# Dense feed-forward gate and up projections recast as a seven-product block scheme with the hidden state in DRAM, and the mixer output projection regrouped

A Trainium2 kernel in Tile, reviewed for correctness before it was run.

## The reference

~~~python
import jax, jax.numpy as jnp
from jax import lax
import numpy as np
D_MODEL = 1024
BATCH = 1
SEQ = 1024
DEPTH = 2
MLA_HEADS = 4
QK_NOPE = 128
QK_ROPE = 64
V_HEAD = 128
Q_RANK = 384
KV_RANK = 256
ROPE_THETA = 10000.0
Q_BLOCK = 128
HG_HEADS = 4
HG_KEY = 128
HG_VAL = 128
HG_CHUNK = 64
MLA_WIDTH = MLA_HEADS * V_HEAD
HG_WIDTH = HG_HEADS * HG_VAL
HG_FDIM = HG_HEADS * HG_KEY
MIX_WIDTH = MLA_WIDTH + HG_WIDTH
IN_COLS = Q_RANK + KV_RANK + QK_ROPE + 2 * HG_FDIM + 2 * HG_WIDTH
DENSE_FF = 2816
N_EXPERTS = 8
TOP_K = 2
EXPERT_FF = 3584
N_DENSE = (DEPTH + 1) // 2
N_MOE = DEPTH // 2
EPS = 1e-6
F_FLOOR = 1e-30
kernel_name = "hybrid_mla_hgrn2_moe_block"
F32 = jnp.float32
NEG_BIG = float(np.finfo(np.float32).min)
def _rmsnorm(x, gain):
    xf = x.astype(F32)
    y = xf * lax.rsqrt(jnp.mean(xf * xf, axis=-1, keepdims=True) + EPS)
    return (y * gain.astype(F32)).astype(x.dtype)
def _rope_tables(positions):
    inv = ROPE_THETA ** (-jnp.arange(0, QK_ROPE, 2, dtype=F32) / QK_ROPE)
    ang = positions.astype(F32)[..., None] * inv
    return jnp.cos(ang), jnp.sin(ang)
def _apply_rope(x, cos, sin):
    x1, x2 = jnp.split(x, 2, axis=-1)
    cos = cos.astype(x.dtype)
    sin = sin.astype(x.dtype)
    return jnp.concatenate([x1 * cos - x2 * sin, x1 * sin + x2 * cos], axis=-1)
def _mla(c_q, c_kv, k_pe, positions, q_a_norm, w_q_b, kv_a_norm, w_kv_b):
    B, S, _ = c_q.shape
    q = (_rmsnorm(c_q, q_a_norm) @ w_q_b).reshape(B, S, MLA_HEADS, QK_NOPE + QK_ROPE)
    q_nope, q_pe = q[..., :QK_NOPE], q[..., QK_NOPE:]
    cos, sin = _rope_tables(positions)
    q_pe = _apply_rope(q_pe, cos[:, :, None, :], sin[:, :, None, :])
    k_pe = _apply_rope(k_pe, cos, sin)
    kv = (_rmsnorm(c_kv, kv_a_norm) @ w_kv_b).reshape(B, S, MLA_HEADS, QK_NOPE + V_HEAD)
    k_nope, v = kv[..., :QK_NOPE], kv[..., QK_NOPE:]
    scale = (QK_NOPE + QK_ROPE) ** -0.5
    nb = S // Q_BLOCK
    qn_blk = (q_nope * scale).reshape(B, nb, Q_BLOCK, MLA_HEADS, QK_NOPE).transpose(1, 0, 2, 3, 4)
    qp_blk = (q_pe * scale).reshape(B, nb, Q_BLOCK, MLA_HEADS, QK_ROPE).transpose(1, 0, 2, 3, 4)
    starts = jnp.arange(nb, dtype=jnp.int32) * Q_BLOCK
    key_idx = jnp.arange(S, dtype=jnp.int32)
    def block(args):
        qn, qp, start = args
        s = jnp.einsum('bqhd,bkhd->bhqk', qn, k_nope, preferred_element_type=F32)
        s = s + jnp.einsum('bqhr,bkr->bhqk', qp, k_pe, preferred_element_type=F32)
        q_idx = start + jnp.arange(Q_BLOCK, dtype=jnp.int32)
        s = jnp.where(key_idx[None, :] <= q_idx[:, None], s, NEG_BIG)
        p = jax.nn.softmax(s, axis=-1).astype(v.dtype)
        return jnp.einsum('bhqk,bkhd->bqhd', p, v)
    o = lax.map(block, (qn_blk, qp_blk, starts))
    return o.transpose(1, 0, 2, 3, 4).reshape(B, S, MLA_WIDTH)
def _hgrn2(q_raw, f_raw, i_in, g_raw, lower_bound, out_norm):
    B, S, _ = q_raw.shape
    nc = S // HG_CHUNK
    q = jax.nn.silu(q_raw.astype(F32))
    z = f_raw.astype(F32)
    lb = lower_bound.astype(F32)
    f = lb + (1.0 - lb) * jax.nn.sigmoid(z)
    log_f = jnp.log(jnp.maximum(f, F_FLOOR))
    k = (1.0 - lb) * jax.nn.sigmoid(-z)
    def to_chunks(t, d):
        return t.reshape(B, nc, HG_CHUNK, HG_HEADS, d).transpose(1, 0, 3, 2, 4)
    qc = to_chunks(q, HG_KEY)
    kc = to_chunks(k, HG_KEY)
    lfc = to_chunks(log_f, HG_KEY)
    vc = to_chunks(i_in.astype(F32), HG_VAL)
    tri = jnp.tril(jnp.ones((HG_CHUNK, HG_CHUNK), dtype=bool))[:, :, None]
    def step(state, inp):
        qb, kb, vb, lfb = inp
        b = jnp.cumsum(lfb, axis=2)
        diff = b[:, :, :, None, :] - b[:, :, None, :, :]
        decay = jnp.where(tri, jnp.exp(jnp.where(tri, diff, 0.0)), 0.0)
        attn = jnp.einsum('bhtd,bhsd,bhtsd->bhts', qb, kb, decay)
        o = jnp.einsum('bhts,bhsv->bhtv', attn, vb) + jnp.einsum('bhtd,bhdv->bhtv', qb * jnp.exp(b), state)
        b_last = b[:, :, -1:, :]
        new_state = jnp.exp(b_last[:, :, 0, :])[..., None] * state + jnp.einsum('bhsd,bhsv->bhdv', kb * jnp.exp(b_last - b), vb)
        return new_state, o
    s0 = jnp.zeros((B, HG_HEADS, HG_KEY, HG_VAL), F32)
    _, o = lax.scan(step, s0, (qc, kc, vc, lfc))
    o = o.transpose(1, 0, 3, 2, 4).reshape(B, S, HG_HEADS, HG_VAL)
    o = _rmsnorm(o, out_norm) * jax.nn.silu(g_raw.astype(F32).reshape(B, S, HG_HEADS, HG_VAL))
    return o.reshape(B, S, HG_WIDTH)
def _swiglu(h, w_gate, w_up, w_down):
    return (jax.nn.silu(h @ w_gate) * (h @ w_up)) @ w_down
def _moe(h, w_router, w_gate, w_up, w_down):
    B, S, D = h.shape
    T = B * S
    xf = h.reshape(T, D)
    logits = jnp.einsum('td,de->te', xf, w_router, preferred_element_type=F32)
    top_logits, top_idx = lax.top_k(logits, TOP_K)
    gates = jax.nn.softmax(top_logits, axis=-1)
    flat_e = top_idx.reshape(-1)
    flat_tok = jnp.repeat(jnp.arange(T, dtype=jnp.int32), TOP_K)
    order = jnp.argsort(flat_e)
    tok_sorted = flat_tok[order]
    xs = xf[tok_sorted]
    group_sizes = jnp.bincount(flat_e, length=N_EXPERTS).astype(jnp.int32)
    hid = jax.nn.silu(lax.ragged_dot(xs, w_gate, group_sizes)) * lax.ragged_dot(xs, w_up, group_sizes)
    ys = lax.ragged_dot(hid, w_down, group_sizes)
    ys = ys * gates.reshape(-1)[order][:, None].astype(ys.dtype)
    out = jnp.zeros_like(xf).at[tok_sorted].add(ys)
    return out.reshape(B, S, D)
def _normal(key, shape, fan_in):
    return jax.random.normal(key, shape, F32) * (fan_in ** -0.5)
def _gain(key, shape):
    return 1.0 + 0.02 * jax.random.normal(key, shape, F32)
def setup_inputs(seed: int = 0) -> dict:
    key = jax.random.key(seed)
    ks = jax.random.split(key, 24)
    x = jax.random.normal(ks[0], (BATCH, SEQ, D_MODEL), F32)
    offset = jax.random.randint(ks[1], (BATCH, 1), 0, 4096, dtype=jnp.int32)
    positions = offset + jnp.arange(SEQ, dtype=jnp.int32)[None, :]
    return {
        "x": x,
        "positions": positions,
        "mix_norm": _gain(ks[2], (DEPTH, D_MODEL)),
        "w_in": _normal(ks[3], (DEPTH, D_MODEL, IN_COLS), D_MODEL),
        "q_a_norm": _gain(ks[4], (DEPTH, Q_RANK)),
        "w_q_b": _normal(ks[5], (DEPTH, Q_RANK, MLA_HEADS * (QK_NOPE + QK_ROPE)), Q_RANK),
        "kv_a_norm": _gain(ks[6], (DEPTH, KV_RANK)),
        "w_kv_b": _normal(ks[7], (DEPTH, KV_RANK, MLA_HEADS * (QK_NOPE + V_HEAD)), KV_RANK),
        "hg_lower_bounds": 0.5 * jax.random.normal(ks[8], (DEPTH, HG_FDIM), F32),
        "hg_out_norm": _gain(ks[9], (DEPTH, HG_VAL)),
        "w_out": _normal(ks[10], (DEPTH, MIX_WIDTH, D_MODEL), MIX_WIDTH),
        "ffn_norm": _gain(ks[11], (DEPTH, D_MODEL)),
        "dense_w_gate": _normal(ks[12], (N_DENSE, D_MODEL, DENSE_FF), D_MODEL),
        "dense_w_up": _normal(ks[13], (N_DENSE, D_MODEL, DENSE_FF), D_MODEL),
        "dense_w_down": _normal(ks[14], (N_DENSE, DENSE_FF, D_MODEL), DENSE_FF),
        "moe_router": _normal(ks[15], (N_MOE, D_MODEL, N_EXPERTS), D_MODEL),
        "moe_w_gate": _normal(ks[16], (N_MOE, N_EXPERTS, D_MODEL, EXPERT_FF), D_MODEL),
        "moe_w_up": _normal(ks[17], (N_MOE, N_EXPERTS, D_MODEL, EXPERT_FF), D_MODEL),
        "moe_w_down": _normal(ks[18], (N_MOE, N_EXPERTS, EXPERT_FF, D_MODEL), EXPERT_FF),
        "final_norm": _gain(ks[19], (D_MODEL,)),
    }
def reference(x, positions, mix_norm, w_in, q_a_norm, w_q_b, kv_a_norm, w_kv_b, hg_lower_bounds, hg_out_norm, w_out, ffn_norm, dense_w_gate, dense_w_up, dense_w_down, moe_router, moe_w_gate, moe_w_up, moe_w_down, final_norm):
    lb_p = jax.nn.softmax(hg_lower_bounds.astype(F32), axis=0)
    lower = jnp.cumsum(lb_p, axis=0) - lb_p[0:1]
    splits = np.cumsum([Q_RANK, KV_RANK, QK_ROPE, HG_FDIM, HG_FDIM, HG_WIDTH]).tolist()
    for l in range(DEPTH):
        h = _rmsnorm(x, mix_norm[l])
        proj = h @ w_in[l]
        c_q, c_kv, k_pe, hq, hf, hi, hg = jnp.split(proj, splits, axis=-1)
        a = _mla(c_q, c_kv, k_pe, positions, q_a_norm[l], w_q_b[l], kv_a_norm[l], w_kv_b[l])
        r = _hgrn2(hq, hf, hi, hg, lower[l], hg_out_norm[l]).astype(x.dtype)
        x = x + jnp.concatenate([a, r], axis=-1) @ w_out[l]
        h = _rmsnorm(x, ffn_norm[l])
        if l % 2 == 0:
            j = l // 2
            x = x + _swiglu(h, dense_w_gate[j], dense_w_up[j], dense_w_down[j])
        else:
            j = l // 2
            x = x + _moe(h, moe_router[j], moe_w_gate[j], moe_w_up[j], moe_w_down[j])
    return _rmsnorm(x, final_norm)
_drawn_inputs = setup_inputs
def setup_inputs(seed=0):
    import zlib
    import numpy as np
    out = dict(_drawn_inputs(seed))
    spreads = {}
    factors = {'q_a_norm': 5.109,
     'kv_a_norm': 4.375,
     'hg_out_norm': 2.769,
     'final_norm': 8.046,
     'hg_lower_bounds': 3.642}
    for name, (base, spread) in spreads.items():
        noise = np.random.default_rng([zlib.crc32(name.encode()), seed]).standard_normal(out[name].shape)
        drawn = base * np.exp(spread * noise) if base else spread * noise
        out[name] = __import__('jax').numpy.asarray(drawn.astype(out[name].dtype))
    for name, factor in factors.items():
        out[name] = (out[name] * factor).astype(out[name].dtype)
    return out
~~~

## The kernel before

This version passed the check below.

Parts that the change does not touch are left out, as marked.

~~~python
from contextlib import ExitStack
import concourse.bass as bass
import concourse.tile as tile
from concourse import mybir
from concourse.bass import ds
from concourse._compat import with_exitstack
F32 = mybir.dt.float32
F32R = mybir.dt.float32r
BF16 = mybir.dt.bfloat16
I32 = mybir.dt.int32
U8 = mybir.dt.uint8
AF = mybir.ActivationFunctionType
OP = mybir.AluOpType
AX = mybir.AxisListType
P = 128
D = 1024
T = 1024
NT = T // P
KD = D // P
H = 4
FF_DENSE = 2816
NE = 8
FF_EXP = 3584
EPS = 1e-6
NEG_BIG = -3.4028234663852886e38
SCALE = (128 + 64) ** -0.5
CAPS = (256, 352, 320, 304, 288, 272, 264, 256)
LEVELS_CAP = ((256, 296, 280, 272, 264, 256, 256, 256), (256, 328, 304, 288, 272, 264, 256, 256))
OVC = 256
NOV = 7
YB = tuple(sum(CAPS[:r]) for r in range(len(CAPS)))
OVB = sum(CAPS)
PADROWS = 384
ROPE_INV = (
# ... lines 35 to 43 left out
TWO_PI = 6.283185307179586
# ... lines 45 to 47 left out
PI_MAX = 3.1415925
MAGIC = 12582912.0
LEVELS = (64, 32, 16, 8, 4, 2, 1)
NFR = 34816
NFF = 17408
class Ring:
    def __init__(self, arena, off, size, n):
        self.arena, self.off, self.size, self.n, self.i = arena, off, size, n, 0
    def __call__(self, *shape):
        o = self.off + (self.i % self.n) * self.size
        self.i += 1
        return view(self.arena, o, *shape)
    @property
    def end(self):
        return self.off + self.size * self.n
def view(arena, off, *shape):
    n = 1
    for s in shape:
        n *= s
    v = arena[:, off:off + n]
    if len(shape) == 1:
        return v
    names = "abcd"[:len(shape)]
    sizes = {names[i]: shape[i] for i in range(1, len(shape))}
    return v.rearrange(f"p ({' '.join(names)}) -> p {' '.join(names)}", **sizes)
class Stop(Exception):
    pass
@with_exitstack
def kernel_body(
    ctx: ExitStack,
    tc: tile.TileContext,
    x, positions, mix_norm, w_in, q_a_norm, w_q_b, kv_a_norm, w_kv_b, hg_lower_bounds,
    hg_out_norm, w_out, ffn_norm, dense_w_gate, dense_w_up, dense_w_down, moe_router,
    moe_w_gate, moe_w_up, moe_w_down, final_norm, out,
    dbg=None, stop=None,
):
    nc = tc.nc
    x2 = x.rearrange("b s d -> (b s) d")
    out2 = out.rearrange("b s d -> (b s) d")
    const = ctx.enter_context(tc.tile_pool(name="const", bufs=1))
    s1p = ctx.enter_context(tc.tile_pool(name="s1p", bufs=4, space=bass.MemoryType.PSUM))
    s2p = ctx.enter_context(tc.tile_pool(name="s2p", bufs=2, space=bass.MemoryType.PSUM))
    dram = ctx.enter_context(tc.tile_pool(name="dram", bufs=1, space=bass.MemoryType.DRAM))
    FR = const.tile([P, NFR], F32R, name="fr_arena")
    FF = const.tile([P, NFF], F32, name="ff_arena")
    def S1():
        return s1p.tile([P, 512], F32, name="s1")
    def S2():
        return s2p.tile([P, 2, 512], F32, name="s2")
    xres = dram.tile([T, D], F32, name="xres")
    mixd = dram.tile([4, P, T], F32, name="mixd")
    tabd = dram.tile([P, T], F32, name="tabd")
    xs = dram.tile([2 * T + PADROWS, D], F32, name="xs")
    ys = dram.tile([OVB, D], F32, name="ys")
    yso = dram.tile([NOV * OVC + 1, D], F32, name="yso")
    def tap(name, src):
        if dbg is not None and name in dbg:
            nc.sync.dma_start(dbg[name], src)
    def at(name):
        if stop == name:
            raise Stop
    ident = const.tile([P, P], F32, name="ident")
    nc.gpsimd.memset(ident, 0.0)
    nc.gpsimd.affine_select(out=ident, in_=ident, pattern=[[-1, P]], compare_op=OP.not_equal,
                            fill=1.0, base=0, channel_multiplier=1)
    psum_m = const.tile([P, P], F32, name="psum_m")
    ident_b = const.tile([P, P], BF16, name="ident_b")
    maskpos = const.tile([P, P], BF16, name="maskpos")
    sm = const.tile([P, 64], F32, name="sm")
    lmask = const.tile([P, len(LEVELS), 2, 64], U8, name="lmask")
    o_q, o_kv, o_hg = sm[:, 0:1], sm[:, 1:2], sm[:, 2:3]
    mhalf = sm[:, 3:11]
    qag = sm[:, 11:17].rearrange("p (l b) -> p l b", l=2)
    kvag = sm[:, 17:21].rearrange("p (l b) -> p l b", l=2)
    hgon = sm[:, 21:23]
    lbr = sm[:, 23:31].rearrange("p (l b) -> p l b", l=2)
    low = sm[:, 31:39].rearrange("p (l b) -> p l b", l=2)
    oml = sm[:, 39:47].rearrange("p (l b) -> p l b", l=2)
    ltmp = sm[:, 47:59].rearrange("p (l b) -> p l b", l=3)
    nc.vector.memset(mhalf, -0.5)
    def mm3(ps, lh, ll, rh, rl, first, last):
        nc.tensor.matmul(ps, lh, rh, start=first, stop=False)
        nc.tensor.matmul(ps, lh, rl, start=False, stop=False)
        nc.tensor.matmul(ps, ll, rh, start=False, stop=last)
    def split(hi, lo, src):
        nc.scalar.activation(hi, src, AF.Copy)
        nc.vector.tensor_sub(lo, src, hi)
    def split_scaled(hi, lo, src, s):
        nc.scalar.activation(hi, src, AF.Copy, scale=s)
        nc.vector.scalar_tensor_tensor(lo, src, s, hi, op0=OP.mult, op1=OP.subtract)
    hT_h = view(FR, 0, KD, T)
    hT_l = view(FR, 8192, KD, T)
    XO = NFF - 8192
    xt = view(FF, XO, NT, D)
    def bcast_row(dst, src):
        nc.sync.dma_start(dst, bass.AP(tensor=src.tensor, offset=src.offset, ap=[[0, P], [1, D]]))
    def rs_of(dst, ss, mean):
        nc.vector.tensor_scalar(dst, ss, mean, EPS, op0=OP.mult, op1=OP.add)
        n = dst.shape[-1]
        nc.gpsimd.tensor_tensor(dst, dst, mhalf[:, 0:n], op=OP.pow)
    def norm_tile(h, xtile, gain, st):
        nc.scalar.activation(h, xtile, AF.Square, accum_out=st[:, 0:1])
        rs_of(st[:, 1:2], st[:, 0:1], 1.0 / D)
        nc.vector.scalar_tensor_tensor(h, xtile, st[:, 1:2], gain, op0=OP.mult, op1=OP.mult)
    def transpose_tile(h, i, halves=False):
        if halves:
            for k0 in (0, 4):
                pv = S1().rearrange("p (k t) -> p k t", t=P)
                for k in range(4):
                    nc.tensor.transpose(pv[:, k, :], h[:, (k0 + k) * P:(k0 + k + 1) * P], ident)
                split(hT_h[:, k0:k0 + 4, i * P:(i + 1) * P], hT_l[:, k0:k0 + 4, i * P:(i + 1) * P], pv)
            return
        ps = S2()
        pv = ps.rearrange("p a b -> p (a b)").rearrange("p (k t) -> p k t", t=P)
        for k in range(KD):
            nc.tensor.transpose(pv[:, k, :], h[:, k * P:(k + 1) * P], ident)
        split(hT_h[:, :, i * P:(i + 1) * P], hT_l[:, :, i * P:(i + 1) * P], pv)
    st_ring = Ring(const.tile([P, 48], F32, name="st"), 0, 2, 24)
    def setup_first():
# ... lines 167 to 177 left out
    def setup_rope():
        nc.vector.tensor_copy(psum_m, ident)
        nc.vector.tensor_add(psum_m[:, 0:64], psum_m[:, 0:64], ident[:, 64:128])
        nc.vector.tensor_copy(psum_m[:, 64:128], psum_m[:, 0:64])
        nc.vector.tensor_copy(ident_b, ident)
        ip = view(FF, 14336, T).bitcast(I32)
        ang = view(FF, 15360, T)
        nn = view(FF, 16384, T)
        row = view(FF, 16384, 2, P)
        for i, v in enumerate(ROPE_INV):
            nc.gpsimd.memset(row[0:1, 0, i:P:32], v)
        nc.gpsimd.memset(row[0:1, 1, 0:64], TWO_PI / 4)
# ... lines 190 to 192 left out
        nc.vector.memset(one1, 1.0)
        pc = S1()
        for i in range(2):
            nc.tensor.matmul(pc[:, i:i + 1], row[0:1, i, :], one1, start=True, stop=True)
        rcol = sm[:, 60:62]
        nc.vector.tensor_copy(rcol, pc[:, 0:2])
# ... lines 199 to 246 left out
    class Weights:
        def __init__(self, l):
            self.raw = Ring(FF, 0, 1024, 2)
            self.wr = Ring(FR, 28672, 1024, 6)
            self.wv = w_in[l].rearrange("(k p) c -> p k c", p=P)
            self.got = {}
        def load(self, c0, n=P):
            r = self.raw(KD, n)
            nc.sync.dma_start(r, self.wv[:, :, c0:c0 + n])
            self.got[c0] = r
        def parts(self, c0, pieces=((0, 0, P),)):
# ... lines 258 to 263 left out
            return wh, wl
    def proj(ps, ws, u, n=512):
        wh, wl = ws
        for o in range(0, 512, n):
# ... lines 268 to 272 left out
    def mixer_in(l, W, first):
# ... lines 274 to 286 left out
        rs4 = view(FF, 8192, 2, 2, 4)
        def latent(b, u, ws):
            g, gi = (0, b) if b < 3 else (1, b - 3)
            gain = qag[:, l, b:b + 1] if g == 0 else kvag[:, l, gi:gi + 1]
# ... lines 291 to 349 left out
        R = {}
# ... lines 351 to 355 left out
        HC = {"q": 704, "f": 1216, "v": 1728, "g": 2240}
# ... lines 357 to 382 left out
    def strided(v, off, dims):
        return bass.AP(tensor=v.tensor, offset=v.offset + off, ap=[v.ap[0]] + dims)
    def early(E, K, c):
        ev = E.rearrange("p m (g w c) -> p m g w c", w=2, c=c)
        for w in range(2):
# ... lines 388 to 392 left out
    def hgrn(h, f, K, Q, G, V, R):
        A = R["a"](NT, P)
# ... lines 395 to 404 left out
        for i, c in enumerate(reversed(LEVELS)):
# ... lines 406 to 408 left out
            E = R["e"](4, P)
# ... lines 410 to 476 left out
    rs4_ring = Ring(const.tile([P, 16], F32, name="rs4"), 0, 4, 4)
    MIXO = (3072, 5120, 7168, 8192)
    mixa = [view(FF, o, T) for o in MIXO]
    st4 = Ring(const.tile([P, 32], F32, name="st4"), 0, 4, 8)
    def attention(l, post):
# ... lines 482 to 484 left out
        PTO = {0: 14336, 1: 14336, 2: 28672, 3: 28672}
# ... lines 486 to 495 left out
        QK = {}
# ... lines 497 to 517 left out
        def proj_q(h, a):
            dh, dl = QK[h][2 * a:2 * a + 2]
            ps = S2()
            for u in range(2):
                us = slice(u * 512, (u + 1) * 512)
                for k in range(3):
                    mm3(ps[:, u, :], wqh[:, k, a * P:(a + 1) * P], wql[:, k, a * P:(a + 1) * P],
                        cq_h[:, k, us], cq_l[:, k, us], k == 0, k == 2)
                if a == 0:
                    split_scaled(dh[:, us], dl[:, us], ps[:, u, :], -SCALE)
                else:
                    t = tmp(512)
                    nc.vector.scalar_tensor_tensor(t, ps[:, u, :], -SCALE, tab[:, us],
                                                   op0=OP.mult, op1=OP.mult)
                    split(dh[:, us], dl[:, us], t)
        def proj_k(h):
            dh, dl = QK[h][4:6]
            ps = S2()
            for u in range(2):
                us = slice(u * 512, (u + 1) * 512)
                for k in range(2):
                    mm3(ps[:, u, :], wkh[:, k, :], wkl[:, k, :], ckv_h[:, k, us], ckv_l[:, k, us],
                        k == 0, k == 1)
                split(dh[:, us], dl[:, us], ps[:, u, :])
        PP = {}
        def scores(h, i):
            qn_h, qn_l, q2_h, q2_l, kn_h, kn_l = QK[h]
            W = (i + 1) * P
            ts = slice(i * P, (i + 1) * P)
            ps = S2()
            npc = 1 if W <= 512 else 2
            w = W // npc
            for c in range(npc):
                n = max(w, 256)
                cs = slice(c * w, c * w + n)
                mm3(ps[:, c, 0:n], qn_h[:, ts], qn_l[:, ts], kn_h[:, cs], kn_l[:, cs], True, False)
                if c == npc - 1:
                    ml, mr = (ident_b, maskpos) if i % 2 == 0 else (maskpos, ident_b)
                    nc.tensor.matmul(ps[:, c, w - P:w], ml, mr, start=False, stop=False)
                mm3(ps[:, c, 0:n], q2_h[:, ts], q2_l[:, ts], kp_h[:, cs], kp_l[:, cs], False, True)
            st = st4(4)
            sv = ps[:, 0:npc, 0:w]
            nc.vector.tensor_reduce(st[:, 0:1], sv, axis=AX.XY, op=OP.min)
            pt = view(FF, P_OFF[p_i[0] % 3], T)
            p_i[0] += 1
            nc.scalar.activation(pt[:, 0:W].rearrange("p (c w) -> p c w", c=npc), sv, AF.Exp,
                                 scale=-1.0, bias=st[:, 0:1], accum_out=st[:, 1:2])
            nc.vector.reciprocal(st[:, 2:3], st[:, 1:2])
            nc.vector.tensor_scalar(pt[:, 0:W], pt[:, 0:W], st[:, 2:3], None, op0=OP.mult)
            PP[h, i] = pt
        def ptv(pp, part):
            nj = 2 * pp + 2
            return view(FR, PTO[pp] + part * nj * 256, nj, 256)
        def turn(h, i):
            pp, pt = i // 2, PP.pop((h, i))
            pt_h, pt_l = ptv(pp, 0), ptv(pp, 1)
            cs = slice((i % 2) * P, (i % 2) * P + P)
            for j0 in range(0, i + 1, 4):
                j1 = min(j0 + 4, i + 1)
                ps = S1().rearrange("p (k t) -> p k t", t=P)
                for j in range(j0, j1):
                    nc.tensor.transpose(ps[:, j - j0, :], pt[:, j * P:(j + 1) * P], ident)
                split(pt_h[:, j0:j1, cs], pt_l[:, j0:j1, cs], ps[:, 0:j1 - j0, :])
        def values(h, pp):
            pt_h, pt_l = ptv(pp, 0), ptv(pp, 1)
            po = S1()
            nj = 2 * pp + 2
            vs = slice((h % 2) * P, (h % 2 + 1) * P)
            for j in range(nj):
                cs = slice(0, 256) if j < nj - 1 else slice(P, 256)
                mm3(po[:, cs], V_h[:, j, vs], V_l[:, j, vs], pt_h[:, j, cs], pt_l[:, j, cs],
                    j == 0, j == nj - 1)
            nc.scalar.activation(mixa[h][:, pp * 256:(pp + 1) * 256], po[:, 0:256], AF.Copy)
        ORDER = [i for pp in (1, 3, 0, 2) for i in (2 * pp, 2 * pp + 1)]
        seq = [(h, i) for h in range(H) for i in ORDER]
        load_v(0)
        load_qk(0)
        proj_v(0, 0)
        proj_v(0, 1)
        proj_q(0, 0)
        proj_k(0)
        proj_q(0, 1)
        todo = {15: [lambda: load_v(1)], 18: [lambda: proj_v(1, 0), lambda: proj_v(1, 1)]}
        for h in range(1, H):
            b0 = (h - 1) * 8
            for d, f in ((1, lambda h=h: load_qk(h)), (3, lambda h=h: proj_q(h, 0)),
                         (8, lambda h=h: proj_k(h)), (8, lambda h=h: proj_q(h, 1))):
                todo.setdefault(b0 + d, []).append(f)
        out_steps = mixer_out_steps(l, post)
        LAG = 1
        for n in range(len(seq) + LAG + 1):
            for f in todo.get(n, []):
                if n % 8 == 0:
                    f()
            if n < len(seq):
                scores(*seq[n])
            for f in todo.get(n, []):
                if n % 8:
                    f()
            m = n - LAG
            if 0 <= m < len(seq):
                turn(*seq[m])
            m -= 1
            if 0 <= m < len(seq) and seq[m][1] % 2 == 1:
                values(seq[m][0], seq[m][1] // 2)
            if n >= 26:
                for _ in range(2):
                    next(out_steps, None)
        at(f"att{l}")
        for _ in out_steps:
            pass
    def mixer_out_steps(l, post):
        raw = Ring(FF, 0, 1024, 3)
        src = x2 if l == 0 else xres
        tap(f"r{l}", mixd)
        first = True
        for n, blocks in enumerate(((4, 5), (6, 7), (0, 1), (2, 3))):
            wr = Ring(FR, (16384, 24576)[n % 2], 1024, 4)
            mr = Ring(FR, (20480, 28672)[n % 2], 1024, 4)
            W, M = [], []
            for b in blocks:
                r = raw(D)
                nc.sync.dma_start(r, w_out[l, b * P:(b + 1) * P, :])
                wh, wl = wr(D), wr(D)
                split(wh, wl, r)
                W.append((wh, wl))
                if b >= 4:
                    m = raw(T)
                    nc.sync.dma_start(m, mixd[b - 4])
                else:
                    m = mixa[b]
                mh, ml = mr(T), mr(T)
                split(mh, ml, m)
                M.append((mh, ml))
                yield
            if n == 3:
                post.begin()
            for i in ((3, 4, 5, 6, 7, 0, 1, 2) if n == 0 else range(NT)):
                if n == 0:
                    nc.sync.dma_start(xt[:, i, :], src[i * P:(i + 1) * P, :])
                for c in range(2):
                    ps = S1()
                    for j in range(2):
                        ts, cs = slice(i * P, (i + 1) * P), slice(c * 512, (c + 1) * 512)
                        mm3(ps, M[j][0][:, ts], M[j][1][:, ts], W[j][0][:, cs], W[j][1][:, cs],
                            j == 0, j == 1)
                    nc.vector.tensor_add(xt[:, i, cs], ps, xt[:, i, cs])
                    yield
                if n == 3:
                    post.tile(i)
        post.end()
    class Staged:
        def __init__(self, begin, first, second, extra=None):
            self.begin, self.first, self.second, self.extra = begin, first, second, extra
            self.late = []
        def tile(self, i):
            self.first(i)
            self.late.append(i)
            if len(self.late) > 2:
                self.second(self.late.pop(0))
            if self.extra is not None:
                self.extra(i)
        def end(self):
            while self.late:
                self.second(self.late.pop(0))
    def norms(gain_row, goff, hoff, extra=None, s1=NT):
        gain, hr, got = view(FF, goff, D), Ring(FF, hoff, D, 3), {}
        def first(i):
            got[i] = hr(D)
            norm_tile(got[i], xt[:, i, :], gain, st_ring(2))
        return Staged(lambda: bcast_row(gain, gain_row), first,
                      lambda i: transpose_tile(got.pop(i), i, i >= s1), extra)
    def ffn_dense(j, post):
        raw = Ring(FF, 0, 2048, 3)
        tmp = Ring(FF, 6144, 512, 4)
        hid = Ring(FR, 16384, 1024, 8)
        wr = Ring(FR, 24576, 1024, 10)
        wr.i = 6
        w_first = Ring(FR, 20480, 1024, 4)
        gv = dense_w_gate[j].rearrange("(k p) c -> p k c", p=P)
        uv = dense_w_up[j].rearrange("(k p) c -> p k c", p=P)
        dv = dense_w_down[j].rearrange("(f p) c -> p f c", p=P)
        for g in range(FF_DENSE // 256):
            rg, ru, rd = raw(KD, 256), raw(KD, 256), raw(2, D)
            nc.sync.dma_start(rg, gv[:, :, g * 256:(g + 1) * 256])
            nc.sync.dma_start(ru, uv[:, :, g * 256:(g + 1) * 256])
            nc.sync.dma_start(rd, dv[:, 2 * g:2 * g + 2, :])
            hids = []
            for f in range(2):
                fs = slice(f * P, (f + 1) * P)
                wgh, wgl, wuh, wul = ((w_first if g + f == 0 else wr)(KD, P) for _ in range(4))
                split(wgh, wgl, rg[:, :, fs])
                split(wuh, wul, ru[:, :, fs])
                hh, hl = hid(T), hid(T)
                hids.append((hh, hl))
                for u in range(2):
                    us = slice(u * 512, (u + 1) * 512)
                    ps = S2()
                    for a, (wh, wl) in enumerate(((wgh, wgl), (wuh, wul))):
                        for k in range(KD):
                            mm3(ps[:, a, :], wh[:, k, :], wl[:, k, :], hT_h[:, k, us],
                                hT_l[:, k, us], k == 0, k == KD - 1)
                    s = tmp(512)
                    nc.scalar.activation(s, ps[:, 0, :], AF.Silu)
                    nc.vector.tensor_mul(s, ps[:, 1, :], s)
                    split(hh[:, us], hl[:, us], s)
            wd = []
            for f in range(2):
                wdh, wdl = wr(D), wr(D)
                split(wdh, wdl, rd[:, f, :])
                wd.append((wdh, wdl))
            if g == FF_DENSE // 256 - 1:
                post.begin()
            for i in range(NT):
                for c in range(2):
                    ts, cs = slice(i * P, (i + 1) * P), slice(c * 512, (c + 1) * 512)
                    ps = S1()
                    for f in range(2):
                        mm3(ps, hids[f][0][:, ts], hids[f][1][:, ts], wd[f][0][:, cs],
                            wd[f][1][:, cs], f == 0, f == 1)
                    nc.vector.tensor_add(xt[:, i, cs], ps, xt[:, i, cs])
                if g == FF_DENSE // 256 - 1:
                    post.tile(i)
        post.end()
    slotx = const.tile([P, 2, NT], I32, name="slotx")
    sloty = const.tile([P, 2, NT], I32, name="sloty")
    sloto = const.tile([P, 2, NT], I32, name="sloto")
    gates = const.tile([P, 2, NT], F32, name="gates")
    last = const.tile([P, 2, NT], F32, name="last")
    ccol = const.tile([P, 2], F32, name="ccol")
    regs_i = const.tile([P, 2, NE], I32, name="regs_i")
    ovt_i = const.tile([P, 3, NE], I32, name="ovt_i")
    lvl_i = const.tile([P, 1], I32, name="lvl_i")
    PICK = CAPS[0]
    h_hi = [view(FR, 5632 + 2 * i * D, D) for i in range(NT)]
    h_lo = [view(FR, 5632 + (2 * i + 1) * D, D) for i in range(NT)]
    WR_FIRST = 7
    oneh = view(FR, 15488 + 15 * 1024, NT, PICK)
    SMALL, SMALL_END = 6144, 8960
    RT, RTG, GCOL = 4096, 4160, 4224
    small = [SMALL]
    def rv(*shape):
        n = 1
        for d in shape:
            n *= d
        v = view(FF, small[0], *shape)
        small[0] += n
        assert small[0] <= SMALL_END
        return v
    def route_steps(j):
        gain = view(FF, 0, D)
        hTr = Ring(FF, 1024, D, 2)
        sq = view(FF, 3072, D)
        rt, rtg, gcol = view(FF, RT, KD, NE), view(FF, RTG, KD, NE), view(FF, GCOL, KD)
        pl = S1()
        st = rv(NT, 2)
        lg = rv(NT, NE)
        def begin():
            bcast_row(gain, ffn_norm[1])
            with nc.allow_non_contiguous_dma(reason="small per-partition constants"):
                nc.sync.dma_start(rt, moe_router[j].rearrange("(k p) e -> p k e", p=P))
                nc.sync.dma_start(gcol, ffn_norm[1].rearrange("(k p) -> p k", p=P))
            nc.vector.tensor_mul(rtg, rt, gcol[:, :, None].to_broadcast([P, KD, NE]))
        def norm(i):
            xi = xt[:, i, :]
            nc.sync.dma_start(xres[i * P:(i + 1) * P, :], xi)
            nc.scalar.activation(sq, xi, AF.Square, accum_out=st[:, i, 0:1])
            rs_of(st[:, i, 1:2], st[:, i, 0:1], 1.0 / D)
        def logits(i):
            xi = xt[:, i, :]
            ps = S2()
            pv = ps.rearrange("p a b -> p (a b)").rearrange("p (k t) -> p k t", t=P)
            for k in range(KD):
                nc.tensor.transpose(pv[:, k, :], xi[:, k * P:(k + 1) * P], ident)
            ht = hTr(KD, P)
            nc.vector.tensor_copy(ht[:, 0:4], pv[:, 0:4])
            nc.scalar.activation(ht[:, 4:8], pv[:, 4:8], AF.Copy)
            for k in range(KD):
                nc.tensor.matmul(pl[:, i * NE:(i + 1) * NE], ht[:, k, :], rtg[:, k, :],
                                 start=(k == 0), stop=(k == KD - 1))
            nc.vector.tensor_scalar(lg[:, i, :], pl[:, i * NE:(i + 1) * NE], st[:, i, 1:2], None,
                                    op0=OP.mult)
            nc.vector.scalar_tensor_tensor(xi, xi, st[:, i, 1:2], gain, op0=OP.mult, op1=OP.mult)
            nc.scalar.activation(h_hi[i], xi, AF.Copy)
            nc.gpsimd.tensor_sub(h_lo[i], xi, h_hi[i])
        return Staged(begin, norm, logits), lg
    def b3(v, axis):
        v = v[:, None, :] if axis == 1 else v[:, :, None]
        return v.to_broadcast([P, NE, NE])
    def bt(v):
        return v[:, None, :].to_broadcast([P, NT, NE])
    def route(j, lg):
        Z = {}
        io, io8, iop = rv(NE), rv(NE), rv(NE)
        nc.gpsimd.iota(io, pattern=[[1, NE]], base=0, channel_multiplier=0,
                       allow_small_or_imprecise_dtypes=True)
        nc.gpsimd.iota(io8, pattern=[[1, NE]], base=-NE, channel_multiplier=0,
                       allow_small_or_imprecise_dtypes=True)
        nc.gpsimd.iota(iop, pattern=[[1, NE]], base=-1, channel_multiplier=0,
                       allow_small_or_imprecise_dtypes=True)
        nc.gpsimd.memset(iop[:, 0:1], NE - 1.0)
        nc.gpsimd.iota(ccol, pattern=[[P, 2]], base=0, channel_multiplier=1,
                       allow_small_or_imprecise_dtypes=True)
        iorow = rv(PICK)
        nc.gpsimd.iota(iorow, pattern=[[1, PICK]], base=0, channel_multiplier=0,
                       allow_small_or_imprecise_dtypes=True)
        tri, ones = rv(P), rv(P)
        nc.gpsimd.memset(ones, 1.0)
# ... lines 826 to 828 left out
        lt = rv(NE, NE)
        nc.vector.tensor_tensor(lt, b3(io, 1), b3(io, 2), op=OP.is_lt)
        crow = rv(4, NE)
        for a, vals in enumerate((LEVELS_CAP[0], LEVELS_CAP[1], CAPS, YB)):
            for r in range(NE):
                nc.gpsimd.memset(crow[:, a, r:r + 1], float(vals[r]))
# ... lines 835 to 852 left out
        M = rv(NT, NE)
# ... lines 854 to 988 left out
    NG = FF_EXP // 256
# ... lines 990 to 996 left out
    def end(steps):
        for _ in steps:
            pass
    def split_e(hi, lo, src):
        nc.scalar.activation(hi, src, AF.Copy)
        n = hi.shape[1] // 4
        for q in range(0, hi.shape[1], n):
            nc.vector.tensor_sub(lo[:, q:q + n], src[:, q:q + n], hi[:, q:q + n])
    class Ex:
        def __init__(self, j, n, cap, ev_reg, xrow_reg, picked=False):
            self.j, self.cap, self.hids = j, cap, {}
            self.ev_reg, self.xrow_reg = ev_reg, xrow_reg
# ... lines 1009 to 1015 left out
        def weights(self):
# ... lines 1017 to 1020 left out
            self.dv = moe_w_down[j, ds(ev, 1)].rearrange("e (f p) c -> p (e f) c", p=P)
        def load(self):
            xrow = nc.sync.value_load(self.xrow_reg, min_val=0, max_val=2 * T)
            for t, (t0, m) in enumerate(self.tiles):
# ... lines 1025 to 1061 left out
        def down(self, g):
# ... lines 1063 to 1077 left out
            banks = {}
            def part(k, f):
                if f == 0:
                    banks[k] = S1()
# ... lines 1082 to 1111 left out
    def experts(j, caps, Z, final_row):
# ... lines 1113 to 1121 left out
        A = Ring(FF, 13184, D, 3)
# ... lines 1123 to 1159 left out
        for r, e in enumerate(es):
            ahead = r + 1 < NE and not (general and r == NE - 2)
            for g in range(NG):
# ... lines 1163 to 1182 left out
                if r == NE - 1 and g == 1:
                    bcast_row(fg, final_row)
                    ps = S2().rearrange("p a (b c) -> p (a b) c", c=P)
                    for i in range(NT):
                        nc.tensor.transpose(ps[:, i, :], last[:, 0, i:i + 1].to_broadcast([P, P]),
                                            ident)
                    for c in range(2):
                        nc.vector.tensor_scalar(one_t[c], ps, ccol[:, c:c + 1], None,
                                                op0=OP.is_equal)
                if r == NE - 1 and g > 0:
                    slot()
                e.down_weights()
            if general and r == NE - 2:
                end(before)
                before = None
# ... lines 1198 to 1204 left out
                with tc.For_i(0, n_ov, 1) as q:
                    o = Ex(j, 1, OVC, ovt_i[0:1, 0, ds(q, 1)], ovt_i[0:1, 1, ds(q, 1)])
                    o.weights()
                    o.load()
                    o.turn()
                    for g in range(NG):
# ... lines 1211 to 1216 left out
                es[r + 1].weights()
                es[r + 1].load()
                es[r + 1].turn()
        e = es[-1]
# ... lines 1221 to 1227 left out
        for c in range(2):
            yh.append(wr_e(D))
            yl.append(wr_e(D))
            for u in range(2):
                us = slice(u * 512, (u + 1) * 512)
                split(yh[c][:, us], yl[c][:, us], e.banks[c][u])
        st = view(FF, 8192, NT, 2)
        hb = Ring(FF, 5120, D, 3)
        for i in range(NT):
            ps = S2()
            for u in range(2):
                us = slice(u * 512, (u + 1) * 512)
                for c in range(2):
                    for a, yy in enumerate((yh, yl)):
                        nc.tensor.matmul(ps[:, u, :], one_t[c][:, i, :], yy[c][:, us],
                                         start=(c == 0 and a == 0), stop=(c == 1 and a == 1))
            a = acc[i]
            nc.vector.scalar_tensor_tensor(a, ps.rearrange("p a b -> p (a b)"),
                                           last[:, 1, i:i + 1], a, op0=OP.mult, op1=OP.add)
            h = hb(D)
            nc.scalar.activation(h, a, AF.Square, accum_out=st[:, i, 0:1])
            rs_of(st[:, i, 1:2], st[:, i, 0:1], 1.0 / D)
            if i in (0, 2, 4):
                nc.scalar.activation(h, a, AF.Copy, scale=st[:, i, 1:2])
                nc.gpsimd.tensor_mul(a, h, fg)
            else:
                nc.vector.scalar_tensor_tensor(a, a, st[:, i, 1:2], fg, op0=OP.mult, op1=OP.mult)
            nc.sync.dma_start(out2[i * P:(i + 1) * P, :], a)
    def ffn_moe(j, lg, final_row):
        Z = route(j, lg)
        at("route")
        lvl = nc.values_load(lvl_i[0:1, 0:1], min_val=0, max_val=2)
        with tc.If(lvl < 1) as c0:
            experts(j, LEVELS_CAP[0], None, final_row)
        with c0.Else():
            with tc.If(lvl < 2) as c1:
                experts(j, LEVELS_CAP[1], None, final_row)
            with c1.Else():
                experts(j, CAPS, Z, final_row)
    def zero_rows():
        zr = view(FF, 8192, D)
        nc.gpsimd.memset(zr, 0.0)
        for i in range(PADROWS // P):
            nc.gpsimd.dma_start(xs[2 * T + i * P:2 * T + (i + 1) * P, :], zr)
        for r in range(NE):
            o = LEVELS_CAP[0][r] if r < NE - 1 else 0
            while o < CAPS[r]:
                n = min(P, CAPS[r] - o)
                nc.gpsimd.dma_start(ys[YB[r] + o:YB[r] + o + n, :], zr[0:n, :])
                o += n
    def mixer_norms(l):
        W, first = Weights(l), []
        def extra(i):
            if i in (0, 2):
                W.load(i // 2 * P)
            if i in (3, 5):
                first.append(W.parts((i - 3) // 2 * P))
        return norms(mix_norm[l], 2048, 6144, extra), W, first
    try:
        st, W, first = mixer_norms(0)
        st.begin()
        for i in range(NT):
            nc.sync.dma_start(xt[:, i, :], x2[i * P:(i + 1) * P, :])
            if i == 0:
                setup_first()
            st.tile(i)
        st.end()
        at("norm0")
        mixer_in(0, W, first)
        attention(0, norms(ffn_norm[0], 4096, 5120, s1=6))
        at("mix0")
        zero_rows()
        st, W, first = mixer_norms(1)
        ffn_dense(0, st)
        for i in range(NT):
            nc.sync.dma_start(xres[i * P:(i + 1) * P, :], xt[:, i, :])
        at("dense")
        mixer_in(1, W, first)
        st, lg = route_steps(0)
        attention(1, st)
        at("mix1")
        ffn_moe(0, lg, final_norm)
    except Stop:
        for i in range(NT):
            nc.sync.dma_start(out2[i * P:(i + 1) * P, :], xt[:, i, :])
_INS = ['x', 'positions', 'mix_norm', 'w_in', 'q_a_norm', 'w_q_b', 'kv_a_norm', 'w_kv_b',
        'hg_lower_bounds', 'hg_out_norm', 'w_out', 'ffn_norm', 'dense_w_gate', 'dense_w_up',
        'dense_w_down', 'moe_router', 'moe_w_gate', 'moe_w_up', 'moe_w_down', 'final_norm']
_OUTS = [((1, 1024, 1024), 'float32')]
_FOLDED = ('x', 'positions')
def _fold(a):
    import numpy as _np
    a = _np.array(a)
    v = a.reshape((a.shape[0], a.shape[1] // (2 * P), 2, P) + a.shape[2:])
    v[:, :, 1] = v[:, :, 1, ::-1].copy()
    return v.reshape(a.shape)
def kernel(**inputs):
    import numpy as _np
    import concourse.bacc as _bacc
    import concourse.tile as _tile
    from concourse import mybir as _mybir
    from concourse.bass_utils import run_bass_kernel_spmd as _run
    nc = _bacc.Bacc("TRN2", target_bir_lowering=False, num_devices=1)
    arrays, args = {}, []
    for name in _INS:
        a = _np.ascontiguousarray(inputs[name])
        if name in _FOLDED:
            a = _fold(a)
        arrays[f"in_{name}_dram"] = a
        args.append(nc.dram_tensor(f"in_{name}_dram", a.shape, _mybir.dt.from_np(a.dtype),
                                   kind="ExternalInput").ap())
    for i, (shape, dtype) in enumerate(_OUTS):
        dt = _mybir.dt.from_np(_np.dtype(dtype))
        args.append(nc.dram_tensor(f"out_{i}_dram", shape, dt, kind="ExternalOutput").ap())
    with _tile.TileContext(nc) as tc:
        kernel_body(tc, *args)
    r = _run(nc, [arrays], core_ids=[0])
    got = tuple(r.results[0][f"out_{i}_dram"] for i in range(len(_OUTS)))
    return _fold(got[0])
~~~

## The change

The dense layer's gate and up projections are computed by the Winograd form of Strassen's algorithm on 2×2 blocks, so each 256-column group needs seven block products instead of eight. The activation-side sums are built once per pair of token tiles while the mixer output finishes. The weight-side sums are built on GpSimd for each group, and the products accumulate in four PSUM banks that are also read part-way. Hidden activations go through a DRAM tile to a separate down-projection loop. The mixer output now accumulates all four attention heads in one PSUM group per tile, and the first gate weights are prepared alongside it.

~~~diff
--- before.py
+++ after.py
@@ -99,8 +99,9 @@
     tabd = dram.tile([P, T], F32, name="tabd")
     xs = dram.tile([2 * T + PADROWS, D], F32, name="xs")
     ys = dram.tile([OVB, D], F32, name="ys")
     yso = dram.tile([NOV * OVC + 1, D], F32, name="yso")
+    hidd = dram.tile([FF_DENSE // P, P, T], F32, name="hidd")
     def tap(name, src):
         if dbg is not None and name in dbg:
             nc.sync.dma_start(dbg[name], src)
     def at(name):
@@ -629,30 +630,23 @@
     def mixer_out_steps(l, post):
         raw = Ring(FF, 0, 1024, 3)
         src = x2 if l == 0 else xres
         tap(f"r{l}", mixd)
-        first = True
-        for n, blocks in enumerate(((4, 5), (6, 7), (0, 1), (2, 3))):
-            wr = Ring(FR, (16384, 24576)[n % 2], 1024, 4)
-            mr = Ring(FR, (20480, 28672)[n % 2], 1024, 4)
+        places = ((16384, 17408, 18432, 19456, 20480, 21504, 22528, 23552),
+                  (0, 1024, 2048, 3072, 4096, 7168, 8192, 9216))
+        for n, blocks in enumerate(((4, 5), (6, 7))):
+            at_w = [view(FR, o, 1024) for o in places[n]]
             W, M = [], []
-            for b in blocks:
+            for j, b in enumerate(blocks):
                 r = raw(D)
                 nc.sync.dma_start(r, w_out[l, b * P:(b + 1) * P, :])
-                wh, wl = wr(D), wr(D)
-                split(wh, wl, r)
-                W.append((wh, wl))
-                if b >= 4:
-                    m = raw(T)
-                    nc.sync.dma_start(m, mixd[b - 4])
-                else:
-                    m = mixa[b]
-                mh, ml = mr(T), mr(T)
-                split(mh, ml, m)
-                M.append((mh, ml))
+                W.append(at_w[2 * j:2 * j + 2])
+                split(*W[j], r)
+                m = raw(T)
+                nc.sync.dma_start(m, mixd[b - 4])
+                M.append(at_w[4 + 2 * j:6 + 2 * j])
+                split(*M[j], m)
                 yield
-            if n == 3:
-                post.begin()
             for i in ((3, 4, 5, 6, 7, 0, 1, 2) if n == 0 else range(NT)):
                 if n == 0:
                     nc.sync.dma_start(xt[:, i, :], src[i * P:(i + 1) * P, :])
                 for c in range(2):
@@ -662,10 +656,30 @@
                         mm3(ps, M[j][0][:, ts], M[j][1][:, ts], W[j][0][:, cs], W[j][1][:, cs],
                             j == 0, j == 1)
                     nc.vector.tensor_add(xt[:, i, cs], ps, xt[:, i, cs])
                     yield
-                if n == 3:
-                    post.tile(i)
+        wv = view(FR, 21504, 4, 2, D)
+        mv = [view(FR, o, 4, 2, 2 * P) for o in (5120, 10240, 19456, 29696)]
+        for b in range(4):
+            r = raw(D)
+            nc.sync.dma_start(r, w_out[l, b * P:(b + 1) * P, :])
+            split(wv[:, b, 0], wv[:, b, 1], r)
+            yield
+        for q in range(4):
+            for b in range(4):
+                split(mv[q][:, b, 0], mv[q][:, b, 1], mixa[b][:, q * 256:(q + 1) * 256])
+        yield
+        post.begin()
+        for i in range(NT):
+            for c in range(2):
+                ts, cs = slice(i % 2 * P, i % 2 * P + P), slice(c * 512, (c + 1) * 512)
+                ps = S1()
+                for b in range(4):
+                    mm3(ps, mv[i // 2][:, b, 0, ts], mv[i // 2][:, b, 1, ts], wv[:, b, 0, cs],
+                        wv[:, b, 1, cs], b == 0, b == 3)
+                nc.vector.tensor_add(xt[:, i, cs], ps, xt[:, i, cs])
+            post.tile(i)
+            yield
         post.end()
     class Staged:
         def __init__(self, begin, first, second, extra=None):
             self.begin, self.first, self.second, self.extra = begin, first, second, extra
@@ -686,52 +700,164 @@
             got[i] = hr(D)
             norm_tile(got[i], xt[:, i, :], gain, st_ring(2))
         return Staged(lambda: bcast_row(gain, gain_row), first,
                       lambda i: transpose_tile(got.pop(i), i, i >= s1), extra)
-    def ffn_dense(j, post):
-        raw = Ring(FF, 0, 2048, 3)
-        tmp = Ring(FF, 6144, 512, 4)
-        hid = Ring(FR, 16384, 1024, 8)
-        wr = Ring(FR, 24576, 1024, 10)
-        wr.i = 6
-        w_first = Ring(FR, 20480, 1024, 4)
-        gv = dense_w_gate[j].rearrange("(k p) c -> p k c", p=P)
+    TN = ("B11", "B21", "T1", "T2", "B22", "T3", "T4")
+    TV = view(FR, 0, 4, 7 * D).rearrange("p q (n a k t) -> p q n a k t", n=7, a=2, t=P)
+    def permuted(i):
+        o = (i % 2) * 512 + (i // 2) * P
+        return slice(o, o + P)
+    def block_norms(gain_row, goff, hoff, toff, beside):
+        gain, hr, got, pv = view(FF, goff, D), Ring(FF, hoff, D, 4), {}, {}
+        t4r = Ring(FF, toff, 512, 2)
+        def begin():
+            bcast_row(gain, gain_row)
+            beside()
+        def first(i):
+            got[i] = hr(D)
+            norm_tile(got[i], xt[:, i, :], gain, st_ring(2))
+        def part(name, i):
+            return tuple(TV[:, i // 2, TN.index(name), a] for a in range(2))
+        def second(i):
+            h = got[i]
+            if i < 6:
+                v = S2().rearrange("p a (k t) -> p a k t", t=P)
+                pv[i] = [v[:, 0], v[:, 1]]
+            else:
+                pv[i] = [S1().rearrange("p (k t) -> p k t", t=P) for _ in range(2)]
+            for k in range(KD):
+                nc.tensor.transpose(pv[i][k // 4][:, k % 4, :], h[:, k * P:(k + 1) * P], ident)
+            if i % 2 == 0:
+                split(*part("B11", i), pv[i][0])
+                split(*part("B21", i), pv[i][1])
+                return
+            (b11, b21), (b12, b22) = pv.pop(i - 1), pv.pop(i)
+            ha, hb = (got.pop(j).rearrange("p (a k t) -> p a k t", a=2, t=P) for j in (i - 1, i))
+            t1, t2, t3, c12 = ha[:, 0], ha[:, 1], hb[:, 0], hb[:, 1]
+            t4 = t4r(4, P)
+            nc.scalar.activation(c12, b12, AF.Copy)
+            nc.vector.tensor_sub(t1, c12, b11)
+            nc.vector.tensor_sub(t2, b22, t1)
+            split(*part("B22", i), b22)
+            nc.vector.tensor_sub(t4, b21, t2)
+            nc.vector.tensor_sub(t3, b22, c12)
+            for name, t in (("T1", t1), ("T2", t2), ("T4", t4), ("T3", t3)):
+                hi, lo = part(name, i)
+                nc.scalar.activation(hi, t, AF.Copy)
+                (nc.vector if i == NT - 1 else nc.gpsimd).tensor_sub(lo, t, hi)
+        return Staged(begin, first, second)
+    def block_sums(raw, s3):
+        a11, a12, a21, a22 = (raw[:, 4 * k:4 * k + 4, m * P:(m + 1) * P]
+                              for m in range(2) for k in range(2))
+        yield a11
+        yield a12
+        nc.gpsimd.tensor_sub(s3, a11, a21)
+        nc.gpsimd.tensor_add(a21, a21, a22)
+        yield a21
+        nc.gpsimd.tensor_sub(a11, a21, a11)
+        yield a11
+        nc.gpsimd.tensor_sub(a12, a12, a11)
+        yield a12
+        yield a22
+        yield s3
+    def block_parts(sums, slots):
+        wh, wl = slots(4, P), slots(4, P)
+        split(wh, wl, next(sums))
+        return wh, wl
+    def block_products(sums, slots, banks, cs, ready=()):
+        (b1, b2, b3, b4), (c11, c12, c21, c22) = banks, cs
+        ready = list(ready)
+        def product(ps, name, first, last=False, pairs=slice(0, 4), ws=None):
+            wh, wl = ws or block_parts(sums, slots)
+            th, tl = (TV[:, pairs, TN.index(name), a] for a in range(2))
+            ps = ps[:, pairs.start * P:pairs.stop * P].rearrange("p (q t) -> p q t", t=P)
+            for k in range(4):
+                for n, (a, b) in enumerate(((wh, th), (wh, tl), (wl, th))):
+                    nc.tensor.matmul(ps, a[:, k, :], b[:, :, k, :],
+                                     start=first and k + n == 0, stop=last and k == 3 and n == 2,
+                                     skip_group_check=True)
+        begin = ((b1, "B11"), (b2, "B21"), (b3, "T1"))
+        if ready:
+            for (ps, name), ws in zip(begin, ready):
+                product(ps, name, True, False, slice(0, 3), ws)
+        for (ps, name), ws in zip(begin, ready or (None,) * 3):
+            product(ps, name, not ready, name == "B21", slice(3 if ready else 0, 4), ws)
+            if name == "B11":
+                nc.scalar.activation(c11, b1, AF.Copy)
+            elif name == "B21":
+                nc.vector.tensor_add(c11, b2, c11)
+        nc.scalar.activation(c22, b3, AF.Copy)
+        product(b1, "T2", False)
+        nc.scalar.activation(c12, b1, AF.Copy)
+        product(b3, "B22", False, True)
+        nc.vector.tensor_add(c12, b3, c12)
+        product(b4, "T4", True, True)
+        nc.scalar.activation(c21, b4, AF.Copy)
+        product(b1, "T3", False, True)
+        nc.vector.tensor_add(c22, b1, c22)
+        nc.vector.tensor_add(c21, b1, c21)
+    class Gate:
+        def __init__(self, j):
+            self.gv = dense_w_gate[j].rearrange("(k p) c -> p k c", p=P)
+            self.raw, self.s3 = view(FF, 2048, KD, 256), view(FF, 1024, 2, 4, P)
+            self.wr = Ring(FR, 28672, 512, 12)
+            self.wr.i = 6
+        def load(self, g):
+            nc.sync.dma_start(self.raw, self.gv[:, :, g * 256:(g + 1) * 256])
+        def early(self):
+            self.load(0)
+            sums = block_sums(self.raw, self.s3[:, 0])
+            self.ready = [block_parts(sums, self.wr) for _ in range(3)]
+            self.sums = iter([next(sums) for _ in range(4)])
+    def ffn_dense(j, gate, post, beside):
         uv = dense_w_up[j].rearrange("(k p) c -> p k c", p=P)
         dv = dense_w_down[j].rearrange("(f p) c -> p f c", p=P)
+        ru, wr = view(FF, 4096, KD, 256), gate.wr
+        cg, cu, s3 = Ring(FF, 6144, 512, 4), Ring(FF, 0, 512, 2), Ring(FF, 1024, 512, 2)
+        cu2 = Ring(FF, 8192, 512, 2)
         for g in range(FF_DENSE // 256):
-            rg, ru, rd = raw(KD, 256), raw(KD, 256), raw(2, D)
-            nc.sync.dma_start(rg, gv[:, :, g * 256:(g + 1) * 256])
             nc.sync.dma_start(ru, uv[:, :, g * 256:(g + 1) * 256])
+            gs = [cg(512) for _ in range(4)]
+            if g == 0:
+                sums, ready = gate.sums, gate.ready
+            else:
+                sums, ready = block_sums(gate.raw, s3(4, P)), ()
+            block_products(sums, wr, [S1() for _ in range(4)], gs, ready)
+            if g < FF_DENSE // 256 - 1:
+                gate.load(g + 1)
+            for c in gs:
+                nc.scalar.activation(c, c, AF.Silu)
+            us = [r(512) for r in (cu, cu, cu2, cu2)]
+            pa, pb = S2(), S2()
+            block_products(block_sums(ru, s3(4, P)), wr, [pa[:, 0], pa[:, 1], pb[:, 0], pb[:, 1]], us)
+            for i, (c, u) in enumerate(zip(gs, us)):
+                nc.vector.tensor_mul(u, u, c)
+                nc.sync.dma_start(hidd[2 * g + i // 2, :, (i % 2) * 512:(i % 2 + 1) * 512], u)
+        raw = Ring(FF, 0, 2048, 3)
+        raw.i = 1
+        hid = Ring(FR, 16384, 1024, 8)
+        wd_r = Ring(FR, 24576, 1024, 8)
+        wd_r.i = 4
+        first = Ring(FR, 0, 1024, 8)
+        for g in range(FF_DENSE // 256):
+            if g == 1:
+                beside()
+            rh, rd = raw(2, T), raw(2, D)
+            nc.sync.dma_start(rh, hidd[2 * g:2 * g + 2].rearrange("f p t -> p f t"))
             nc.sync.dma_start(rd, dv[:, 2 * g:2 * g + 2, :])
-            hids = []
+            hids, wd = [], []
             for f in range(2):
-                fs = slice(f * P, (f + 1) * P)
-                wgh, wgl, wuh, wul = ((w_first if g + f == 0 else wr)(KD, P) for _ in range(4))
-                split(wgh, wgl, rg[:, :, fs])
-                split(wuh, wul, ru[:, :, fs])
-                hh, hl = hid(T), hid(T)
+                a, b = ((first, first) if g == 0 else (hid, wd_r))
+                hh, hl, wdh, wdl = a(T), a(T), b(D), b(D)
+                split(hh, hl, rh[:, f, :])
+                split(wdh, wdl, rd[:, f, :])
                 hids.append((hh, hl))
-                for u in range(2):
-                    us = slice(u * 512, (u + 1) * 512)
-                    ps = S2()
-                    for a, (wh, wl) in enumerate(((wgh, wgl), (wuh, wul))):
-                        for k in range(KD):
-                            mm3(ps[:, a, :], wh[:, k, :], wl[:, k, :], hT_h[:, k, us],
-                                hT_l[:, k, us], k == 0, k == KD - 1)
-                    s = tmp(512)
-                    nc.scalar.activation(s, ps[:, 0, :], AF.Silu)
-                    nc.vector.tensor_mul(s, ps[:, 1, :], s)
-                    split(hh[:, us], hl[:, us], s)
-            wd = []
-            for f in range(2):
-                wdh, wdl = wr(D), wr(D)
-                split(wdh, wdl, rd[:, f, :])
                 wd.append((wdh, wdl))
             if g == FF_DENSE // 256 - 1:
                 post.begin()
             for i in range(NT):
                 for c in range(2):
-                    ts, cs = slice(i * P, (i + 1) * P), slice(c * 512, (c + 1) * 512)
+                    ts, cs = permuted(i), slice(c * 512, (c + 1) * 512)
                     ps = S1()
                     for f in range(2):
                         mm3(ps, hids[f][0][:, ts], hids[f][1][:, ts], wd[f][0][:, cs],
                             wd[f][1][:, cs], f == 0, f == 1)
@@ -1293,13 +1419,13 @@
             st.tile(i)
         st.end()
         at("norm0")
         mixer_in(0, W, first)
-        attention(0, norms(ffn_norm[0], 4096, 5120, s1=6))
+        gate = Gate(0)
+        attention(0, block_norms(ffn_norm[0], 4096, 5120, 0, gate.early))
         at("mix0")
-        zero_rows()
         st, W, first = mixer_norms(1)
-        ffn_dense(0, st)
+        ffn_dense(0, gate, st, zero_rows)
         for i in range(NT):
             nc.sync.dma_start(xres[i * P:(i + 1) * P, :], xt[:, i, :])
         at("dense")
         mixer_in(1, W, first)
~~~

## The check

The check is the build for the chip, then a run in the instruction-level simulator with its race detector on. The run must end, and the outputs must be finite and agree with the reference within bounds. The ways it can end:

A. it passes
B. a data race: two accesses to the same memory (SBUF, PSUM or DRAM) that nothing orders, a PSUM bank conflict among them
C. a semaphore race: a wait that different increments can meet, or an increment or clear that is not ordered with a wait and can change what the wait sees
D. deadlock or hang: instructions wait on each other for ever, whether the build finds the cycle, the simulator stops, or the run times out
E. NaN or inf turns up in an output or on the way
F. wrong values: finite, but they differ from the reference by more than the check allows
G. a read of memory that was never written or still holds another tile's data, or an access out of bounds
H. the build refuses the kernel: no space, an operand or instruction that the hardware rules do not allow, or a check of the builder such as low-precision accumulation
I. the chip stops the program with an error

## The review, before the run

**Algebra.** `block_sums` yields A11, A12, S1=A21+A22, S2=S1−A11, S4=A12−S2, A22, S3=A11−A21. These meet B11, B21, T1, T2, B22, T4, T3 in that order.
- c11 = P1+P2.
- b1 then holds P1+P6, and c12 adds b3 = P5+P3.
- After T3, b1 = P1+P6+P7. c22 adds P5, and c21 adds A22·(B21−T2), which matches `tensor_sub(t4, b21, t2)`.

All four outputs are right. Each in-place sum runs only after the old value was split or, for A21, read for S3. In `early` the four remaining views (a11, a12, a22, s3) are distinct memory.

**Token order.** Even tiles are column half 0 and odd tiles half 1, with the pair index inside. `permuted(i)` gives (i%2)·512+(i//2)·128. The `hidd` row 2g+i//2 matches `dv`'s row block.

**FR overlap, layer 0.** TV pair q covers 7168q to 7168(q+1).
- `second(i-2)` runs in `tile(i)`. mv[0] (5120–7168) is overwritten at tile 3, after tiles 0 and 1.
- mv[1] (10240–12288) is overwritten at tile 5, and mv[2] (19456–21504) at tile 7.
- wv (21504–29696) is overwritten only in `end()`.
- The early gate parts start at ring index 6, 31744–34816, above mv[3], which ends at 31744.

**FR overlap, layer 1.** `h_hi`/`h_lo` of tile 2 (9728–11776) is written at tile 4, after mv[1]'s last use. Tile 7's (19968–22016) is written in `end()`.

**Timing against attention.** Iterations 26–33 advance `out_steps` 16 times. The first block group has 18 yields, so `places[1]`, wv and mv all follow attention in program order. `places[0]` equals the old layout.

**FF overlap.** During `block_norms`: t4r 0–1024, s3 1024–1536, gate raw 2048–4096, gain 4096–5120, hr 5120–9216. All are disjoint, and every `mixa` was split before `post.begin()`. Four `hr` slots suffice, since tile 4 reuses slot 0 after `second(1)` finished with it.

**Down loop, last group.** `rh` is at 0–2048 and `rd` at 2048–4096, both split before `post.begin()`. `wd_r` index 40 gives 24576–28672, clear of `W.parts` at 28672. hT (0–16384) is clear of `hid`. `zr` at 8192 is reused only by tracked accesses.

**PSUM slots.** S2 holds one even and one odd transpose tile, two of two. Tiles 6 and 7 take all four S1 slots and release them without needing any later PE work. Gate uses four S1 and up uses two S2 per group. No slot cycle appears.

**PSUM accumulation.** The doubtful place is the `ready` path. `start=True` covers columns 0–383, and pair 3 later writes 384–511 with `start=False`. The Trainium skill's PSUM page says a first matmul clears the written bits of the whole 2 KiB bank on the quadrants it writes. All 128 partitions are written, so pair 3's first matmul overwrites and the rest accumulate. Nothing restarts that bank in between.

b1 and b3 are read before their group stops. The same page allows a synchronised read of a partial sum, and bank-level dependencies order it against the next product. `skip_group_check=True` covers the unusual grouping. The ACT read of `b22` and the DVE read for `t2` share a bank, and same-bank pairs of two engines within a tensor are serialised.

**Operands.** Each DVE subtraction takes at most one PSUM input. GpSimd sees only SBUF. The moving operand is [P, 4, 128], 512 columns, one bank.

**DRAM.** `hidd` is a tracked tile like `mixd`. All 22×1024 columns are stored before they are read.

**Numerics.** One Winograd level raises rounding error a few times over a three-term high/low product. A flipped top-2 choice is possible but unlikely.

**Least trust.** The split-column start in `block_products` under `ready`, together with the mid-group reads.

Chances: A 80, B 4, C 1, D 3, E 2, F 4, G 2, H 4, I 0.
Forecast: A

## The result

The version passed the check. It also gave the right result on a Trainium2 chip.

## Which parts matter

Each of these was run through the same check:

- the change without its part at lines 633 to 654 (from `first = True`) of the kernel before: gave wrong values ("output 0 (1, 1024, 1024): relative error 7.642e-01 (under 2e-2 is asked for); farthest at (0, 428, 468): 16.80023765563965 for -20.010486602783203")

## Why

The version passed, so the reasons below rest on counting the printed lines. The one run with a part left out settles less than it seems to, as the last paragraphs show.

**Regions of FR that change owner.** `TV` gives each pair of token tiles 7168 columns, and its pairs lie over the buffers of the mixer projection. `Staged.tile(i)` calls `second` for tile i−2.
- The call in `tile(3)` writes 2048–7168, over `mv[0]` at 5120–7168, which only tiles 0 and 1 read.
- The call in `tile(5)` writes 9216–14336, over `mv[1]`.
- The call in `tile(7)` writes 16384–21504, over `mv[2]`.
- Pair 3, at 21504–28672, lies over `wv` and is written only in `post.end()`.

Each overwrite therefore follows the last read in code order, and Tile makes it wait. If `second` ran two tiles earlier, the `mv` regions would still be safe, since `post.tile(i)` follows tile i's products, but `second(6)` would write 21504–23552 over `wv` before tile 7 reads it: finite wrong values, not a race (not run).

**The early gate parts.** `post.begin()` stands before the tile loop, so whatever it writes must not lie over older data that the loop still reads. `self.wr.i = 6` puts six parts of 512 at 31744–34816, just above `mv[3]`, which ends at 31744. Starting at index 0 would put them at 28672–31744, over the low part of the last `wv` block and over `mv[3]` (not run alone).

**The accumulation split by columns.** With `ready`, the first product starts columns 0–383 of a bank, and pair 3 adds 384–511 with `start=False`. The Trainium skill's PSUM page says a first matmul clears the written bits of its whole bank on the quadrants it writes. Pair 3 therefore finds clear bits and overwrites, then accumulates. A second `start=True` there would clear the bits of 0–383 again. The next product into `b1` or `b3` would then replace the partial sum in those columns (not run).

**Partial sums read in mid-group.** `b1` is copied to `c11`, to `c12`, and finally added into `c22` and `c21`. `b3` is copied to `c22` before `B22` adds to it. Tile's dependencies hold each later product behind the read. With T4 = B21−T2 the seven products give all four outputs with plus signs.

**Token order.** The block scheme puts even tiles in columns 0–511 and odd tiles in 512–1023. `permuted(i)` undoes this in the down projection. A plain `i * P` slice agrees with it for tiles 0 and 7 alone and would add the hidden rows of tiles 1 to 6 to other tokens (not run).

**What the left-out part shows.** The run dropped the new loop head and kept the new tail. The old loop then covers all of `(4, 5), (6, 7), (0, 1), (2, 3)`, and the new tail adds heads 0 to 3 again, in both layers. That alone gives wrong values.

More breaks in the same mixture. `post.begin()` runs at `n == 3` as well as in the tail. In layer 0 the first call loads gate weights into FF 2048–4096, over `mixa[0]` at 3072–4096, before the tail splits it. It also puts gate parts over the low half of head 3 at FR 31744. The second call takes ring slots 0 to 5 and overwrites part of `wv` and all of `mv[3]`.

That run therefore shows that the two halves of the regrouping belong together. It does not say which of these causes made the error of 7.642e-01. It does not test the block scheme, the split start or the ring offset by itself, and the margin under 2e-2 is not shown.

## On a chip

A simulator pass leaves open whether the silicon's written bits behave as modelled when a bank is started on part of its columns and read in mid-group; the Trainium skill's PSUM page says a mistake there raises no error and only a comparison finds it. The run on the Trainium2 chip gave the right result, which closes this for that run; nothing shown tells how many runs or which inputs it covered.

## The review in hindsight

The forecast of A was right. The deciding step was the FR table, which set each `TV` write against the last tile that reads the `mv` or `wv` region beneath it, with the lag of two tiles counted. The second was closing the `ready` path with the bank-wide clearing of bits, after naming it as the place of least trust.

There are small real gaps. The FF check covers the layer-0 `block_norms` only. In layer 1 `route_steps` writes `sq` at 3072–4096 over `mixa[0]`, and `hTr` at 1024–3072 over the raw ring. Both are safe for the reason given for layer 0: `post.begin()` follows the last split of `mixa`, and the splits from the raw ring come before that. The review names only tile 7's `h_hi`/`h_lo` as written in `end()`. Tile 6's, at 17920–19968, also overlaps `mv[2]` and is written there too. It also leaves out that `pl` holds one S1 slot from the first router matmul onward. None of these changes the verdict.

## What to carry to other kernels

When one arena is handed from one phase to the next by offsets, list for each region the last read and the next write in code order, with the pipeline lag counted: Tile orders conflicting accesses as the code does, so a write placed too early gives wrong values, not a race. When a column piece of a PSUM bank has more products to come while another piece begins, check that the later piece does not start a group of its own, because starting clears the written bits of the whole bank on the quadrants written; pieces that are each finished before the next begins, as in `pl`, are another case. When a loop is split into a shortened loop and a new tail, the two must change together: with the old loop kept beside the new tail here, the values came out wrong.
